# Hyena filter spectra: the first-row bias correction moved to the GpSimd queue, and the last attention output store moved into the spectra block

A Trainium2 kernel in raw Bass, reviewed for correctness before it was run.

## The reference

~~~python
import math
import jax
import jax.numpy as jnp
from jax import lax
import numpy as np
D_MODEL = 1024
BATCH = 1
SEQ = 1024
DEPTH = 1
GRID_W = 64
CTX_LEN = 256
N_HEADS = 8
N_KV_HEADS = 2
HEAD_DIM = 64
GROUP = N_HEADS // N_KV_HEADS
ATTN_W = N_HEADS * HEAD_DIM
KV_W = N_KV_HEADS * HEAD_DIM
WINDOW = 128
BLOCK = 128
HYENA_W = D_MODEL // 2
HYENA_ORDER = 2
FILTER_BANDS = 16
FILTER_EMB = 1 + 2 * FILTER_BANDS
FILTER_HIDDEN = 64
DECAY_TARGET = 1e-2
FAST_DECAY_PCT = 0.3
SLOW_DECAY_PCT = 1.5
ROPE_BASE = 10000.0
AXIS_ROT = HEAD_DIM // 2
N_EXPERTS = 16
EC_CAPACITY = 2
D_FF = 2048
N_BRANCHES = 2
EPS = 1e-6
NEG = -1e30
OFF_Q = 3 * HYENA_W
OFF_K = OFF_Q + ATTN_W
OFF_V = OFF_K + KV_W
OFF_G = OFF_V + KV_W
IN_W = OFF_G + N_BRANCHES * D_MODEL
kernel_name = 'hybrid_hyena_swa_ec_dit_layer'
def _rms(x, g):
    xf = x.astype(jnp.float32)
    y = xf * lax.rsqrt(jnp.mean(xf * xf, axis=-1, keepdims=True) + EPS)
    return (y * g.astype(jnp.float32)).astype(x.dtype)
def _short_conv(u, w, b):
    L = u.shape[1]
    up = jnp.pad(u, ((0, 0), (1, 1), (0, 0)))
    return up[:, :L] * w[0] + up[:, 1:L + 1] * w[1] + up[:, 2:] * w[2] + b
def _hyena_filters(L, fw1, fb1, fw2, fb2, fw3, fb3, ffreq, fout):
    f32 = jnp.float32
    t = jnp.linspace(0.0, 1.0, L, dtype=f32)[:, None]
    w = 2.0 * math.pi * jnp.arange(L, dtype=f32)[:, None] / L
    fr = jnp.linspace(1e-4, FILTER_BANDS - 1, FILTER_BANDS, dtype=f32)[None, :]
    feat = jnp.concatenate([t, jnp.cos(fr * w), -jnp.sin(fr * w)], axis=-1)
    fq = ffreq.astype(f32)
    h = jnp.sin(fq * (feat @ fw1.astype(f32) + fb1.astype(f32)))
    h = jnp.sin(fq * (h @ fw2.astype(f32) + fb2.astype(f32)))
    h = jnp.sin(fq * (h @ fw3.astype(f32) + fb3.astype(f32)))
    h = (h @ fout.astype(f32)).reshape(L, HYENA_ORDER, 2, HYENA_W)
    min_decay = math.log(DECAY_TARGET) / SLOW_DECAY_PCT
    max_decay = math.log(DECAY_TARGET) / FAST_DECAY_PCT
    deltas = jnp.linspace(min_decay, max_decay, HYENA_W, dtype=f32)
    decay = jnp.exp(-t * jnp.abs(deltas))
    h = h * decay[:, None, None, :]
    k = jnp.concatenate([h[:, :, 0], jnp.zeros((1, HYENA_ORDER, HYENA_W), f32), h[:0:-1, :, 1]], axis=0)
    return jnp.fft.rfft(k, axis=0)
def _hyena(u, conv_w, conv_b, kf, hyena_bias):
    L = u.shape[1]
    z = _short_conv(u, conv_w, conv_b)
    v, x1, x2 = jnp.split(z, 3, axis=-1)
    y = v.astype(jnp.float32)
    for o, gate in enumerate((x1, x2)):
        yf = jnp.fft.rfft(y, n=2 * L, axis=1)
        y = jnp.fft.irfft(yf * kf[:, o], n=2 * L, axis=1)[:, :L] + hyena_bias[o].astype(jnp.float32) * y
        y = gate.astype(jnp.float32) * y
    return y.astype(u.dtype)
def _axial_rope(L):
    rows = L // GRID_W
    f32 = jnp.float32
    row = jnp.repeat(jnp.arange(rows, dtype=f32), GRID_W)
    col = jnp.tile(jnp.arange(GRID_W, dtype=f32), rows)
    inv = ROPE_BASE ** (-jnp.arange(0, AXIS_ROT, 2, dtype=f32) / AXIS_ROT)
    ang = jnp.concatenate([row[:, None] * inv, col[:, None] * inv], axis=-1)
    return jnp.cos(ang)[None, :, None, :], jnp.sin(ang)[None, :, None, :]
def _rope(x, cos, sin):
    xf = x.astype(jnp.float32)
    xe, xo = xf[..., 0::2], xf[..., 1::2]
    out = jnp.stack([xe * cos - xo * sin, xe * sin + xo * cos], axis=-1).reshape(x.shape)
    return out.astype(x.dtype)
def _window_attention(q, k, v, kc, vc, sink):
    B, L = q.shape[:2]
    nb = L // BLOCK
    nw = 3 * BLOCK
    nc = kc.shape[1]
    scale = HEAD_DIM ** -0.5
    qb = q.reshape(B, nb, BLOCK, N_KV_HEADS, GROUP, HEAD_DIM)
    def bands(t):
        tp = jnp.pad(t, ((0, 0), (BLOCK, BLOCK), (0, 0), (0, 0))).reshape(B, nb + 2, BLOCK, N_KV_HEADS, HEAD_DIM)
        return jnp.concatenate([tp[:, :-2], tp[:, 1:-1], tp[:, 2:]], axis=2)
    kw, vw = bands(k), bands(v)
    s_win = jnp.einsum('bnqhgd,bnkhd->bnhgqk', qb, kw).astype(jnp.float32) * scale
    rel = jnp.arange(nw)[None, :] - BLOCK - jnp.arange(BLOCK)[:, None]
    kpos = (jnp.arange(nb)[:, None] - 1) * BLOCK + jnp.arange(nw)[None, :]
    mask = (jnp.abs(rel) <= WINDOW)[None] & ((kpos >= 0) & (kpos < L))[:, None, :]
    s_win = jnp.where(mask[None, :, None, None], s_win, NEG)
    s_ctx = jnp.einsum('bnqhgd,bchd->bnhgqc', qb, kc).astype(jnp.float32) * scale
    snk = jnp.broadcast_to(sink.astype(jnp.float32).reshape(N_KV_HEADS, GROUP)[None, None, :, :, None, None],
                           s_win.shape[:-1] + (1,))
    p = jax.nn.softmax(jnp.concatenate([s_win, s_ctx, snk], axis=-1), axis=-1)
    o = (jnp.einsum('bnhgqk,bnkhd->bnqhgd', p[..., :nw].astype(v.dtype), vw)
         + jnp.einsum('bnhgqc,bchd->bnqhgd', p[..., nw:nw + nc].astype(v.dtype), vc))
    return o.reshape(B, L, ATTN_W)
def _ctx_attention(qc, kc, vc, sink):
    B, Lc = qc.shape[:2]
    q = qc.reshape(B, Lc, N_KV_HEADS, GROUP, HEAD_DIM)
    s = jnp.einsum('bqhgd,bkhd->bhgqk', q, kc).astype(jnp.float32) * (HEAD_DIM ** -0.5)
    snk = jnp.broadcast_to(sink.astype(jnp.float32).reshape(N_KV_HEADS, GROUP)[None, :, :, None, None],
                           s.shape[:-1] + (1,))
    p = jax.nn.softmax(jnp.concatenate([s, snk], axis=-1), axis=-1)
    o = jnp.einsum('bhgqk,bkhd->bqhgd', p[..., :Lc].astype(vc.dtype), vc)
    return o.reshape(B, Lc, ATTN_W)
def _merge(y_a, y_b, gate_logits, w_branch_a, w_branch_b, w_out):
    ga, gb = jnp.split(jax.nn.sigmoid(gate_logits), 2, axis=-1)
    return (ga * (y_a @ w_branch_a) + gb * (y_b @ w_branch_b)) @ w_out
def _expert_choice(h, router, w_gate, w_up, w_down):
    B, L, D = h.shape
    cap = EC_CAPACITY * L // N_EXPERTS
    aff = jax.nn.softmax((h @ router).astype(jnp.float32), axis=-1)
    g, idx = lax.top_k(jnp.swapaxes(aff, 1, 2), cap)
    idx_flat = idx.reshape(B, N_EXPERTS * cap)
    bidx = jnp.arange(B)[:, None]
    xin = h[bidx, idx_flat].reshape(B, N_EXPERTS, cap, D)
    a = jnp.einsum('becd,edf->becf', xin, w_gate)
    b = jnp.einsum('becd,edf->becf', xin, w_up)
    y = jnp.einsum('becf,efd->becd', jax.nn.silu(a) * b, w_down)
    y = (y * g[..., None].astype(y.dtype)).reshape(B, N_EXPERTS * cap, D)
    return jnp.zeros_like(h).at[bidx, idx_flat].add(y)
def _layer(x, ctx, mod_x, mod_c, norm1, norm2, w_in, conv_w, conv_b, filt, hyena_bias,
           q_norm, k_norm, attn_sink, w_branch_a, w_branch_b, w_out, router, w_gate, w_up, w_down,
           update_ctx):
    B, L, _ = x.shape
    Lc = ctx.shape[1]
    sh1, sc1, g1, sh2, sc2, g2 = jnp.split(mod_x, 6, axis=-1)
    ch1, cc1, cg1, ch2, cc2, cg2 = jnp.split(mod_c, 6, axis=-1)
    hc = _rms(ctx, norm1) * (1 + cc1) + ch1
    if update_ctx:
        zc = hc @ w_in
        kvc = zc[..., OFF_K:OFF_G]
    else:
        kvc = hc @ w_in[:, OFF_K:OFF_G]
    kc = _rms(kvc[..., :KV_W].reshape(B, Lc, N_KV_HEADS, HEAD_DIM), k_norm)
    vc = kvc[..., KV_W:].reshape(B, Lc, N_KV_HEADS, HEAD_DIM)
    hx = _rms(x, norm1) * (1 + sc1) + sh1
    zx = hx @ w_in
    y_a = _hyena(zx[..., :OFF_Q], conv_w, conv_b, _hyena_filters(L, *filt), hyena_bias)
    cos, sin = _axial_rope(L)
    q = _rope(_rms(zx[..., OFF_Q:OFF_K].reshape(B, L, N_HEADS, HEAD_DIM), q_norm), cos, sin)
    k = _rope(_rms(zx[..., OFF_K:OFF_V].reshape(B, L, N_KV_HEADS, HEAD_DIM), k_norm), cos, sin)
    v = zx[..., OFF_V:OFF_G].reshape(B, L, N_KV_HEADS, HEAD_DIM)
    y_b = _window_attention(q, k, v, kc, vc, attn_sink)
    x_new = x + g1 * _merge(y_a, y_b, zx[..., OFF_G:], w_branch_a, w_branch_b, w_out)
    hx2 = _rms(x_new, norm2) * (1 + sc2) + sh2
    x_new = x_new + g2 * _expert_choice(hx2, router, w_gate, w_up, w_down)
    ctx_new = ctx
    if update_ctx:
        y_ac = _hyena(zc[..., :OFF_Q], conv_w, conv_b, _hyena_filters(Lc, *filt), hyena_bias)
        qc = _rms(zc[..., OFF_Q:OFF_K].reshape(B, Lc, N_HEADS, HEAD_DIM), q_norm)
        y_bc = _ctx_attention(qc, kc, vc, attn_sink)
        ctx_new = ctx + cg1 * _merge(y_ac, y_bc, zc[..., OFF_G:], w_branch_a, w_branch_b, w_out)
        hc2 = _rms(ctx_new, norm2) * (1 + cc2) + ch2
        ctx_new = ctx_new + cg2 * _expert_choice(hc2, router, w_gate, w_up, w_down)
    return x_new, ctx_new
def setup_inputs(seed: int = 0) -> dict:
    key = jax.random.key(seed)
    ks = jax.random.split(key, 32)
    f32 = jnp.float32
    D = D_MODEL
    def nrm(k, shape, scale):
        return jax.random.normal(k, shape, f32) * scale
    return {
        'x': nrm(ks[0], (BATCH, SEQ, D), 1.0),
        'c': nrm(ks[1], (BATCH, D), 1.0),
        'ctx': nrm(ks[2], (BATCH, CTX_LEN, D), 1.0),
        'c_ctx': nrm(ks[3], (D,), 1.0),
        'ada_w': nrm(ks[4], (DEPTH, D, 6 * D), 0.5 * D ** -0.5),
        'ada_b': nrm(ks[5], (DEPTH, 6 * D), 0.02),
        'norm1': 1.0 + nrm(ks[6], (DEPTH, D), 0.02),
        'norm2': 1.0 + nrm(ks[7], (DEPTH, D), 0.02),
        'w_in': nrm(ks[8], (DEPTH, D, IN_W), D ** -0.5),
        'conv_w': nrm(ks[9], (DEPTH, 3, 3 * HYENA_W), 3 ** -0.5),
        'conv_b': nrm(ks[10], (DEPTH, 3 * HYENA_W), 0.02),
        'filt_w1': nrm(ks[11], (DEPTH, FILTER_EMB, FILTER_HIDDEN), FILTER_EMB ** -0.5),
        'filt_b1': nrm(ks[12], (DEPTH, FILTER_HIDDEN), 0.02),
        'filt_w2': nrm(ks[13], (DEPTH, FILTER_HIDDEN, FILTER_HIDDEN), FILTER_HIDDEN ** -0.5),
        'filt_b2': nrm(ks[14], (DEPTH, FILTER_HIDDEN), 0.02),
        'filt_w3': nrm(ks[15], (DEPTH, FILTER_HIDDEN, FILTER_HIDDEN), FILTER_HIDDEN ** -0.5),
        'filt_b3': nrm(ks[16], (DEPTH, FILTER_HIDDEN), 0.02),
        'filt_freq': 1.0 + nrm(ks[17], (DEPTH, FILTER_HIDDEN), 0.02),
        'filt_out': nrm(ks[18], (DEPTH, FILTER_HIDDEN, HYENA_ORDER * 2 * HYENA_W), 0.05 * FILTER_HIDDEN ** -0.5),
        'hyena_bias': nrm(ks[19], (DEPTH, HYENA_ORDER, HYENA_W), 0.5),
        'q_norm': 1.0 + nrm(ks[20], (DEPTH, HEAD_DIM), 0.02),
        'k_norm': 1.0 + nrm(ks[21], (DEPTH, HEAD_DIM), 0.02),
        'attn_sink': nrm(ks[22], (DEPTH, N_HEADS), 0.5),
        'w_branch_a': nrm(ks[23], (DEPTH, HYENA_W, D), HYENA_W ** -0.5),
        'w_branch_b': nrm(ks[24], (DEPTH, ATTN_W, D), ATTN_W ** -0.5),
        'w_out': nrm(ks[25], (DEPTH, D, D), D ** -0.5),
        'router': nrm(ks[26], (DEPTH, D, N_EXPERTS), D ** -0.5),
        'w_gate': nrm(ks[27], (DEPTH, N_EXPERTS, D, D_FF), D ** -0.5),
        'w_up': nrm(ks[28], (DEPTH, N_EXPERTS, D, D_FF), D ** -0.5),
        'w_down': nrm(ks[29], (DEPTH, N_EXPERTS, D_FF, D), D_FF ** -0.5),
    }
def reference(x, c, ctx, c_ctx, ada_w, ada_b, norm1, norm2, w_in, conv_w, conv_b,
              filt_w1, filt_b1, filt_w2, filt_b2, filt_w3, filt_b3, filt_freq, filt_out,
              hyena_bias, q_norm, k_norm, attn_sink, w_branch_a, w_branch_b, w_out,
              router, w_gate, w_up, w_down):
    for l in range(DEPTH):
        mod_x = (jax.nn.silu(c) @ ada_w[l] + ada_b[l])[:, None, :]
        mod_c = (jax.nn.silu(c_ctx) @ ada_w[l] + ada_b[l])[None, None, :]
        filt = (filt_w1[l], filt_b1[l], filt_w2[l], filt_b2[l], filt_w3[l], filt_b3[l], filt_freq[l], filt_out[l])
        x, ctx = _layer(x, ctx, mod_x, mod_c, norm1[l], norm2[l], w_in[l], conv_w[l], conv_b[l], filt,
                        hyena_bias[l], q_norm[l], k_norm[l], attn_sink[l], w_branch_a[l], w_branch_b[l],
                        w_out[l], router[l], w_gate[l], w_up[l], w_down[l], l < DEPTH - 1)
    return x
_drawn_inputs = setup_inputs
def setup_inputs(seed=0):
    import zlib
    import numpy as np
    out = dict(_drawn_inputs(seed))
    spreads = {}
    factors = {'ctx': 5.868,
     'ada_b': 3.804,
     'norm1': 8.0,
     'norm2': 28.031,
     'conv_b': 8.0,
     'filt_b1': 6.303,
     'filt_b2': 5.316,
     'filt_b3': 4.033,
     'filt_freq': 8.0,
     'q_norm': 64.0,
     'k_norm': 64.0,
     'attn_sink': 8.0}
    for name, (base, spread) in spreads.items():
        noise = np.random.default_rng([zlib.crc32(name.encode()), seed]).standard_normal(out[name].shape)
        drawn = base * np.exp(spread * noise) if base else spread * noise
        out[name] = jnp.asarray(drawn.astype(out[name].dtype))
    for name, factor in factors.items():
        out[name] = (out[name] * factor).astype(out[name].dtype)
    return out
~~~

## The kernel before

This version passed the check below.

Parts that the change does not touch are left out, as marked.

~~~python
from contextlib import ExitStack
import numpy as np
import concourse.bass as bass
from concourse import mybir
P = 128
D = 1024
L = 1024
LC = 256
KD = D // P
NT = L // P
NTC = LC // P
NTA = NT + NTC
LA = L + LC
HY = 512
NCH = HY // P
HC = HY // 2
ORD = 2
LQ = L // 4
FC = LQ // P
NH = 8
NKV = 2
HD = 64
OFF_Q = 3 * HY
OFF_G = OFF_Q + NH * HD + 2 * NKV * HD
QKV = OFF_G - OFF_Q
NE = 16
CAP = 2 * L // NE
AFF = 32 + NE
FF = 2048
BANDS = 16
EMB = 1 + 2 * BANDS
FH = 64
EPS = 1e-6
TWO_PI = 2.0 * np.pi
PI_HI = 6.28125
PI_LO = TWO_PI - PI_HI
MAGIC = 1.5 * 2.0 ** 23
H2 = 2 * FH
NEG = -1e30
GRID_W = 64
NG = NH + NKV
GRP = NH // NKV
ROT = HD // 2
# ... lines 44 to 48 left out
ALU = mybir.AluOpType
ACT = mybir.ActivationFunctionType
AX = mybir.AxisListType.X
UW = 256
QKV_UNITS = QKV // UW
HY_UNITS = OFF_Q // UW
G_UNITS = 2 * D // UW
UNITS = QKV_UNITS + HY_UNITS + G_UNITS
FH2 = FF // D
HU = 4
GU = 2 * HU * FH2
EU = GU + FF // 256
RAW, PARTS = 12, 4
AHEAD = 3
TURNS = 6
TURN_AT = {8: 0, 9: 1, 16: 2, 17: 3, 19: 4, 20: 5}
# ... lines 65 to 70 left out
def shape_constants():
# ... lines 72 to 81 left out
    col = np.tile(np.arange(GRID_W, dtype=f), L // GRID_W)
# ... lines 83 to 102 left out
def build(nc, A, out):
    root = ExitStack()
    with root:
        taken = []
        def sem(name):
            taken.append(nc.alloc_semaphore(name=name))
# ... lines 109 to 113 left out
        def scope(stack):
            def sb(name, shape, dt=F32):
                return stack.enter_context(nc.sbuf_tensor(name, shape, dt))
            def ps(name, shape, dt=F32):
                return stack.enter_context(nc.psum_tensor(name, shape, dt))
# ... lines 119 to 121 left out
        g["z_dram"] = nc.dram_tensor("z_dram", [OFF_Q, L], F32).ap()
        g["gate_dram"] = nc.dram_tensor("gate_dram", [2 * D, L], F32).ap()
        g["yb_dram"] = nc.dram_tensor("yb_dram", [NH * HD, L], F32).ap()
        g["mb_dram"] = nc.dram_tensor("mb_dram", [D, L // 2], F32).ap()
        g["xn2_dram"] = nc.dram_tensor("xn2_dram", [L, D], F32).ap()
# ... lines 127 to 135 left out
        g["hid"] = right.enter_context(nc.sbuf_tensor("hid", [H2, L // 2], F32, side="right"))
        with ExitStack() as s12:
# ... lines 138 to 147 left out
            g["tf"] = right.enter_context(nc.sbuf_tensor("dft_in", [P, 10, FC, LQ], F32, side="right"))
            g["decay"] = filters.enter_context(nc.sbuf_tensor("decay_in", [P, NT, HY], F32, side="right"))
            g["fpm"] = filters.enter_context(nc.sbuf_tensor("fpm", [H2, ORD, 2, HY], F32, side="right"))
            g["y_out"] = filters.enter_context(nc.sbuf_tensor("y_out", [P, 2, 512], F32, side="right"))
            g["y_stored"] = [nc.alloc_semaphore(name=f"y_stored{i}") for i in range(2)]
            attention(g)
            give_back()
        with ExitStack() as s:
# ... lines 156 to 164 left out
            g["late"] = root.enter_context(nc.sbuf_tensor("late", [P, L], F32, side="right"))
            g["affT"] = g["late"][0:AFF, 0:L // 2]
            with ExitStack() as below:
                g["mT_hi"], g["mT_lo"] = (below.enter_context(nc.sbuf_tensor(n, [P, KD, L], F32R, side="right"))
                                          for n in ("mT_hi", "mT_lo"))
            g["ring"] = root.enter_context(nc.sbuf_tensor("ring", [P, RAW, 2048], F32, side="right"))
# ... lines 171 to 181 left out
def front(g):
# ... lines 183 to 185 left out
    GROUPS = [(h, k) for h in range(3) for k in range(KD)]
    SECTIONS = 2 * D // 512
    EARLY = 8
# ... lines 189 to 197 left out
    BANKS = 6
# ... lines 199 to 202 left out
    with ExitStack() as s:
# ... lines 204 to 269 left out
        NZ, NGT = 2 * HY_UNITS, 2 * G_UNITS
        ADA = 4 * D // UW
        GATES = QKV_UNITS + HY_UNITS
        ROWS_AT = UNITS - 2
# ... lines 274 to 276 left out
        with nc.Block() as block:
            @block.sync
            def _(sp):
# ... lines 280 to 339 left out
                for i in range(2):
                    sp.wait_ge(z_stored[i], 16 * (NZ // 2))
            @block.gpsimd
            def _(pool):
                pool.memset(ident[:], 0.0).then_inc(consts, 1)
# ... lines 345 to 351 left out
            def _(act):
# ... lines 353 to 407 left out
                for i, (h, k) in enumerate(GROUPS):
                    a, n = tokens(h)
                    if i % 2:
                        v = int(h == 2)
                        act.wait_ge(x_t, i + 1)
                        if i >= 3:
                            act.wait_ge(lo_ready, i - 2)
                        act.activation(hf[:, i % 3, :n], p_x[:, i % 3, :n], ACT.Identity, bias=mod[:, k, v:v + 1],
                                       scale=scale[:, k, v:v + 1]).then_inc(h_f_act, 1)
                        act.wait_ge(h_f_act, i // 2 + 1)
# ... lines 418 to 448 left out
            def _(dve):
# ... lines 450 to 460 left out
                def filter_layer(layer):
# ... lines 462 to 469 left out
                    dve.wait_ge(f_step, at + 2)
                    dve.tensor_scalar(kn[layer], kn[layer], -MAGIC, None, ALU.add).then_inc(f_step, 1)
                    dve.wait_ge(f_step, at + 3)
                    dve.scalar_tensor_tensor(out=un[layer], in0=kn[layer], scalar=-PI_HI, in1=un[layer], op0=ALU.mult, op1=ALU.add)\
# ... lines 474 to 482 left out
                def norm_tokens(a, b):
                    for t in range(a, b):
                        dve.tensor_scalar(x[:, t, :], x[:, t, :], r0[:, t:t + 1], None, ALU.mult).then_inc(xn_ready, 1)
                copy_section(0)
                copy_section(1)
# ... lines 488 to 537 left out
                def ada_part(m):
# ... lines 539 to 541 left out
                    a = acc[:, m % 2]
                    dve.tensor_scalar(a, ada2[:, 0, :], sil[:, 0, 0:1], None, ALU.mult).then_inc(acc_step, 1)
                    for k in range(1, KD):
                        dve.wait_ge(acc_step, (KD - 1) * m + k)
# ... lines 546 to 548 left out
                def head_squares(i):
                    a = 0 if i < NT else NH
                    w_ = (NG - a) * HD
                    src = qkv[:, i, HD * a:HD * NG]
                    if i:
                        dve.wait_ge(ssq_ready, i + 1)
                    dve.tensor_tensor(sq[:, 0:w_], src, src, ALU.mult).then_inc(sq_ready, 1)
                    dve.wait_ge(sq_ready, i + 1)
                    dve.tensor_reduce(ssq[:, i, a:NG], sq[:, 0:w_].rearrange("p (h d) -> p h d", d=HD), AX, ALU.add)\
                       .then_inc(ssq_ready, 1)
                rope_steps = 0
                def norm_heads(i):
                    nonlocal rope_steps
                    x = qkv[:, i, 0:NG * HD].rearrange("p (h d) -> p h d", d=HD)
                    r_ = rstd[:, i, :].unsqueeze(2).broadcast_to([P, NG, HD])
                    if i:
                        dve.wait_ge(qn_ready, i)
                    if i < NT:
                        def pairs(t, spec):
                            return t[:, 0:NH].rearrange(spec, s=NKV, g=GRP)
                        dve.tensor_tensor(pairs(xn, "p (g s) d -> p s g d"), pairs(x, "p (s g) d -> p s g d"),
                                          pairs(r_, "p (s g) d -> p s g d"), ALU.mult)
# ... lines 571 to 581 left out
                    s_ = sin[:, i, :].unsqueeze(1).broadcast_to([P, NG, ROT])
                    even, odd = xn[:, :, 0:HD:2], xn[:, :, 1:HD:2]
                    for r, a, b in zip(rope, (even, odd, even, odd), (c, s_, s_, c)):
                        dve.tensor_tensor(r, a, b, ALU.mult).then_inc(rope_step, 1)
                    rope_steps += 4
                    dve.wait_ge(rope_step, rope_steps)
                    dve.tensor_tensor(x[:, :, 0:HD:2], rope[0], rope[1], ALU.subtract)
                    dve.tensor_tensor(x[:, :, 1:HD:2], rope[2], rope[3], ALU.add).then_inc(qn_ready, 1)
                def gate_rows():
                    dve.wait_ge(sums_done, ADA)
# ... lines 592 to 612 left out
                for u in range(UNITS):
# ... lines 614 to 622 left out
                    if u == QKV_UNITS:
# ... lines 624 to 627 left out
                        dve.wait_ge(ssq_ready, NTA + 1)
                        dve.tensor_scalar(ssq[:], ssq[:], 1.0 / HD, EPS, ALU.mult, ALU.add).then_inc(q_step, 1)
                    if u == QKV_UNITS + 1:
                        inverse_root(dve, q_root, q_step, 1, ssq[:], root[:], rstd[:], tmp[:])
# ... lines 632 to 656 left out
            def _(pe):
# ... lines 658 to 663 left out
                def project(i):
# ... lines 665 to 674 left out
                    for k in range(KD):
                        if h is None:
                            mm = three(pe, pz[:, bank(i), 0:UW], h_hi[:, k, P * c:P * c + P], h_lo[:, k, P * c:P * c + P],
                                       hi[:, k, :], lo[:, k, :], k == 0, k == KD - 1)
# ... lines 679 to 741 left out
                    if 3 <= i < 3 + KD:
                        first_three(i - 3)
                    if i >= 12 and i % 2 == 0:
                        project((i - 6) // 2)
                for i in range(EARLY + 1, len(groups)):
                    project(i)
                    if i == EARLY + 4:
                        pe.wait_ge(sin_ready, 2)
                        pe.matmul(p_f[:], w3, hid[:], start=True, stop=True).then_inc(fz_ready, 1)
def inverse_root(dve, act_root, step, at, v, root, r, tmp, roots=1):
    dve.wait_ge(act_root, roots)
    dve.reciprocal(r, root).then_inc(step, 1)
    dve.wait_ge(step, at + 1)
    dve.tensor_tensor(tmp, r, r, ALU.mult).then_inc(step, 1)
    dve.wait_ge(step, at + 2)
    dve.tensor_tensor(tmp, tmp, v, ALU.mult).then_inc(step, 1)
    dve.wait_ge(step, at + 3)
    dve.tensor_scalar(tmp, tmp, -0.5, 1.5, ALU.mult, ALU.add).then_inc(step, 1)
    dve.wait_ge(step, at + 4)
    dve.tensor_tensor(r, r, tmp, ALU.mult).then_inc(step, 1)
    dve.wait_ge(step, at + 5)
def attention(g):
    nc, sem, A = g["nc"], g["sem"], g["A"]
    ident, qkv = g["ident"], g["qkv"]
    U = NT * NH
    SC = HD ** -0.5
    with ExitStack() as s:
        sb, ps = g["scope"](s)
        nsink = sb("nsink", [P, NKV, GRP])
        sinks = sb("sinks", [P, GRP, NKV])
        sel = sb("sel_in", [NH, GRP, P])
        qS = sb("qS", [P, 3, NKV, GRP, P], F32R)
        kS = sb("kS", [P, NKV, LA], F32R)
        k_lo = sb("k_lo", [P, NKV, LA], F32R)
        negI, m_prev, m_next = (sb(n, [P, P], BF16) for n in ("negI", "m_prev", "m_next"))
        mx, nm, rs = (sb(n, [P, U]) for n in ("mx", "nm", "rs"))
        es0, es, r = (sb(n, [P, 2, NH]) for n in ("es0", "es", "r_sum"))
        r_t = sb("r_t", [NH, 2, P])
        probs = sb("probs", [P, 3, 640])
        pT = sb("pT", [P, 2, NKV, 5, GRP, P])
        o_raw = sb("o_raw", [P, 512])
        yb = g["y_out"]
        fout, fpm = sb("fout", [H2, ORD, 2, HY]), g["fpm"]
        p_s = ps("p_s", [P, 2, 1024])
# ... lines 786 to 795 left out
        r_turned, r_copied, r_spread = sem("r_turned"), sem("r_copied"), sem("r_spread")
        y_stored = g["y_stored"]
        K_NEAR, K_MID, K_FAR = (NT, NT + 1, 0, 1), (2, 3, 4, 5), (6, 7)
        def blocks(n):
# ... lines 800 to 802 left out
        def rows(kv):
            return slice(HD * kv, HD * kv + HD)
        NEAR_JOB, MID_JOB, FAR_JOB = 1, 3, 4
        KEYS = {NEAR_JOB: (0, 512), MID_JOB: (512, 1024), FAR_JOB: (1024, LA)}
        KEYS_AT = {1: MID_JOB, 3: FAR_JOB}
        def values_bank(n):
            return p_w if n == NT - 1 else p_o
        def turn_at(n):
            return 1 if n else 4
        def q_job(n):
            return n + 4 if n else 2
        with nc.Block() as block:
            @block.sync
            def _(sp):
                sp.dma_start(nsink[:].rearrange("p k j -> p (k j)"), A["attn_sink"][0, :].partition_broadcast(P))\
                  .then_inc(small_in, 16)
                sp.dma_start(sel[:].rearrange("m j c -> m (j c)"), A["sel"]).then_inc(small_in, 16)
                for i in range(2):
                    sp.wait_ge(g["g_stored"][i], 16 * G_UNITS)
                for h in range(2):
                    sp.dma_start(fout[FH * h:FH * h + FH].rearrange("h a b c -> h (a b c)"), A["filt_out"][0])\
                      .then_inc(fout_in, 16)
                sp.dma_start(g["decay"][:].rearrange("p t n -> p (t n)"), A["decay"]).then_inc(early_in, 16)
                sp.dma_start(g["tf"][:].rearrange("p m c n -> p (m c n)"), A["dft"]).then_inc(early_in, 16)
                for n in range(NT):
                    sp.wait_ge(yb_ready, n + 1)
                    for kv in range(NKV):
                        dst = g["yb_dram"][HD * GRP * kv:HD * GRP * (kv + 1), P * n:P * n + P]
                        sp.dma_start(dst.rearrange("(j d) t -> d j t", d=HD),
                                     yb[HD * kv:HD * kv + HD, n % 2].rearrange("d (j t) -> d j t", j=GRP))\
                          .then_inc(y_stored[n % 2], 16)
                sp.wait_ge(early_in, 32)
            @block.gpsimd
            def _(pool):
                pool.memset(negI[:], 0.0).then_inc(mask_step, 1)
                pool.memset(m_prev[:], 0.0).then_inc(mask_step, 1)
                pool.memset(m_next[:], 0.0).then_inc(mask_step, 1)
                pool.wait_ge(mask_step, 3)
                pool.affine_select(out=negI[:], in_=negI[:], compare_op=ALU.not_equal, fill=NEG, base=0,
                                   pattern=[[-1, P]], channel_multiplier=1).then_inc(masks, 1)
                pool.affine_select(out=m_prev[:], in_=m_prev[:], compare_op=ALU.is_ge, fill=1.0, base=0,
                                   pattern=[[1, P]], channel_multiplier=-1).then_inc(masks, 1)
                pool.affine_select(out=m_next[:], in_=m_next[:], compare_op=ALU.is_ge, fill=1.0, base=0,
                                   pattern=[[-1, P]], channel_multiplier=1).then_inc(masks, 1)
                pool.wait_ge(fout_in, 32)
                for z, op in ((0, ALU.add), (1, ALU.subtract)):
                    pool.tensor_tensor(fpm[:, :, z, :], fout[:, :, 0, :], fout[:, :, 1, :], op).then_inc(fpm_ready, 1)
                pool.wait_ge(fpm_ready, 2)
            @block.scalar
            def _(act):
                def q_high(n, bank):
                    act.wait_ge(qk_turned, q_job(n))
                    if n >= 3:
                        act.wait_ge(s_done, NH * (n - 2))
                    for kv in range(NKV):
                        ins = act.activation(qS[rows(kv), n % 3, kv].rearrange("p j t -> p (j t)"), bank[rows(kv), :],
                                             ACT.Copy)
                    ins.then_inc(qk_hi, 1)
                def k_high(job, src):
                    a, b = KEYS[job]
                    act.wait_ge(qk_turned, job)
                    for kv in range(NKV):
                        ins = act.activation(kS[rows(kv), kv, a:b], src[rows(kv), 0:b - a], ACT.Copy)
                    ins.then_inc(qk_hi, 1)
                def k_beside(job):
                    a, b = KEYS[job]
                    act.wait_ge(qk_hi, job)
                    for kv in range(NKV):
                        ins = act.activation(kS[rows(1 - kv), kv, a:b], kS[rows(kv), kv, a:b].bitcast(F32), ACT.Copy)
                    ins.then_inc(k_both, 1)
                k_high(NEAR_JOB, p_q)
                q_high(0, p_o)
                k_beside(NEAR_JOB)
                def context_copy(u):
                    n, h = divmod(u, NH)
                    j, kv = divmod(h, NKV)
                    act.wait_ge(c_turned, u + 1)
                    if n >= 2 and h == 0:
# ... lines 881 to 891 left out
                for u in range(U):
# ... lines 893 to 895 left out
                    if u >= 3:
                        act.wait_ge(w_turned, u - 2)
                        act.wait_ge(c_turned, u - 2)
                    act.activation(probs[:, u % 3, 0:768 - a], p_s[:, u % 2, a:768], ACT.Exp, bias=nm[:, u:u + 1],
                                   scale=SC, accum_out=rs[:, u:u + 1]).then_inc(exp_ready, 1)
                    if u:
# ... lines 902 to 915 left out
            def _(dve):
                def q_low(n, bank):
                    dve.wait_ge(qk_hi, q_job(n))
                    for kv in range(NKV):
                        ins = dve.tensor_tensor(qS[rows(1 - kv), n % 3, kv].rearrange("p j t -> p (j t)"), bank[rows(kv), :],
                                                qS[rows(kv), n % 3, kv].rearrange("p j t -> p (j t)").bitcast(F32),
                                                ALU.subtract)
                    ins.then_inc(qk_lo, 1)
                def k_low(job, src):
                    a, b = KEYS[job]
                    dve.wait_ge(qk_hi, job)
                    for kv in range(NKV):
                        ins = dve.tensor_tensor(k_lo[rows(kv), kv, a:b], src[rows(kv), 0:b - a],
                                                kS[rows(kv), kv, a:b].bitcast(F32), ALU.subtract)
                    ins.then_inc(qk_lo, 1)
                def shift(u):
                    n, h = divmod(u, NH)
                    j, kv = divmod(h, NKV)
                    dve.wait_ge(s_done, u + 1)
                    dve.reduce_max(mx[:, u:u + 1], p_s[:, u % 2, first_column(n):768], AX).then_inc(max_ready, 1)
# ... lines 936 to 938 left out
                def window_copy(u):
                    n, h = divmod(u, NH)
                    j, kv = divmod(h, NKV)
                    c = len(blocks(n))
                    dve.wait_ge(w_turned, u + 1)
# ... lines 944 to 966 left out
                def divide(n):
                    dve.wait_ge(r_spread, n + 1)
                    dve.wait_ge(o_copied, n + 1)
                    if n >= 2:
                        dve.wait_ge(y_stored[n % 2], 32 * (n // 2))
                    dve.tensor_tensor(yb[:, n % 2], o_raw[:], p_o[:], ALU.mult).then_inc(yb_ready, 1)
                for kv in range(NKV):
                    dve.tensor_scalar(k_lo[rows(1 - kv), kv], g["ones"][rows(1 - kv), 0:1].to_broadcast([HD, LA]), 0.0, None,
                                      ALU.mult).then_inc(k_zero, 1)
                k_low(NEAR_JOB, p_q)
                q_low(0, p_o)
                dve.wait_ge(small_in, 32)
                dve.tensor_scalar(sinks[:], nsink[:].rearrange("p k j -> p j k"), -1.0, None, ALU.mult)\
                   .then_inc(sinks_ready, 1)
                dve.wait_ge(sinks_ready, 1)
# ... lines 982 to 1005 left out
            def _(pe):
                def turn_q(n, bank):
                    for j in range(GRP):
                        mm = pe.transpose(bank[:, P * j:P * j + P], qkv[:, n, P * j:P * j + P], ident[:])
                    mm.then_inc(qk_turned, 1)
                def turn_k(tiles, bank):
                    for i, t in enumerate(tiles):
                        mm = pe.transpose(bank[:, P * i:P * i + P], qkv[:, t, HD * NH:HD * NG], ident[:])
                    mm.then_inc(qk_turned, 1)
                def fill(count):
# ... lines 1016 to 1020 left out
                pe.wait_ge(masks, 3)
                pe.wait_ge(k_zero, NKV)
                def scores(u):
                    n, h = divmod(u, NH)
                    j, kv = divmod(h, NKV)
                    b, a, out = blocks(n), first_column(n), p_s[:, u % 2]
                    both = qS[:, n % 3, kv, j, :]
# ... lines 1028 to 1055 left out
                def values(n, part):
# ... lines 1057 to 1069 left out
                    i, t = tiles[part]
                    for kv in range(NKV):
                        v = HD * (NG + kv)
                        mm = pe.matmul(values_bank(n)[HD * kv:HD * kv + HD, :], qkv[:, t, v:v + HD],
                                       pT[:, n % 2, kv, i].rearrange("p j t -> p (j t)"),
                                       start=part == 0, stop=part == len(tiles) - 1)
# ... lines 1076 to 1083 left out
                def spread(n):
                    pe.wait_ge(r_copied, n + 1)
                    pe.wait_ge(o_copied, n + 1)
                    for j in range(GRP):
                        mm = pe.matmul(p_o[:, P * j:P * j + P], sel[:, j, :], r_t[:, n % 2], start=True, stop=True)
                    mm.then_inc(r_spread, 1)
# ... lines 1090 to 1119 left out
def hyena(g, right, filters):
    with right, ExitStack() as outer:
        sbo, _ = g["scope"](outer)
        KS = sbo("kspec", [P, 2 * ORD, FC, 2, 4, HC])
# ... lines 1124 to 1131 left out
def spectra(g, KS, ti):
    nc, sem, A = g["nc"], g["sem"], g["A"]
    hid, fpm, decay, tf, ya = g["hid"], g["fpm"], g["decay"], g["tf"], g["ya"]
    SETS = 2 * ORD
    with ExitStack() as s:
        sb, ps = g["scope"](s)
        pm = sb("pm", [P, 2, NT, 2, HC])
        bias, row0 = sb("bias_in", [1, 2, HC]), sb("row0", [1, HC])
        cp = sb("k_cp", [P, 2, 2, HC])
        half = sb("k_half", [P, 2, 2, 2, HC])
        pj = ps("p_k", [P, 4, 2, 512])
        bias_in = [sem(f"bias_in{i}") for i in range(2)]
        v_in = sem("v_in")
        job, freed = sem("k_job"), sem("k_freed")
        row_step, pm_ready = sem("row_step"), sem("pm_ready")
        cp_ready, half_ready, ks_ready = sem("k_cp_ready"), sem("k_half_ready"), sem("ks_ready")
        Q = (0, 2, 1, 3)
        def filter_job(i, q):
            return 8 * i - 4 * (i > 0) + Q.index(q)
        def spectrum_job(i, c, odd):
            return 8 * (i + 1) - 4 * (i == SETS - 1) + 2 * c + odd
        def pm_at(i):
            return pm[:, i % 2]
        with nc.Block() as block:
            @block.sync
            def _(sp):
                def load_bias(i):
                    sp.dma_start(bias[:, i % 2], A["hyena_bias"][0, i // 2, HC * (i % 2):HC * (i % 2) + HC].unsqueeze(0))\
                      .then_inc(bias_in[i % 2], 16)
                load_bias(0)
                load_bias(1)
                sp.dma_start(ya[:], g["z_dram"][0:HY, :].rearrange("(c p) t -> p c t", p=P)).then_inc(v_in, 16)
                sp.dma_start(ti[:].rearrange("p m c n -> p (m c n)"), A["idft"]).then_inc(v_in, 16)
                for i in range(2, SETS):
                    sp.wait_ge(pm_ready, 4 * (i - 2) + 1)
                    load_bias(i)
                sp.wait_ge(v_in, 32)
                for i in range(2):
                    sp.wait_ge(g["y_stored"][i], 32 * (NT // 2))
            @block.tensor
            def _(pe):
                def filters(i):
                    o, ch = i // 2, HC * (i % 2)
                    for q in range(2):
                        n = filter_job(i, q)
                        if n >= 4:
                            pe.wait_ge(freed, n - 2)
                        for h in range(FC):
                            at = 2 * P * q + P * h
                            for half_ in range(2):
                                rows = slice(FH * half_, FH * half_ + FH)
                                b = pj[:, (n + half_) % 4, h].rearrange("p (z n) -> p z n", z=2)
                                mm = pe.matmul(b, hid[rows, at:at + P], fpm[rows, o, :, ch:ch + HC], start=True, stop=True)
                                if h == FC - 1:
                                    mm.then_inc(job, 1)
                def spectrum(i):
                    pe.wait_ge(pm_ready, 4 * (i + 1))
                    p, m = ([pm_at(i)[:, FC * q:FC * q + FC, z] for q in range(4)] for z in range(2))
                    for c in range(FC):
                        n = spectrum_job(i, c, 0)
                        pe.wait_ge(freed, n - 3)
                        b = pj[:, n % 4].rearrange("p b (z n) -> p b z n", z=2)
                        class_sum(pe, b[:, 0, 0], tf[:, 0], p[0], c)
                        class_sum(pe, b[:, 0, 1], tf[:, 5], m[2], c)
                        class_sum(pe, b[:, 1, 0], tf[:, 4], p[2], c)
                        class_sum(pe, b[:, 1, 1], tf[:, 1], m[0], c).then_inc(job, 1)
                        n = spectrum_job(i, c, 1)
                        pe.wait_ge(freed, n - 3)
                        b = pj[:, n % 4].rearrange("p b (z n) -> p b z n", z=2)
                        class_sum(pe, b[:, 0, 0], tf[:, 2], p[1], c, last=False)
                        class_sum(pe, b[:, 0, 0], tf[:, 6], p[3], c, first=False)
                        class_sum(pe, b[:, 0, 1], tf[:, 3], m[1], c, last=False)
                        class_sum(pe, b[:, 0, 1], tf[:, 7], m[3], c, first=False)
                        class_sum(pe, b[:, 1, 0], tf[:, 3], p[1], c, last=False)
                        class_sum(pe, b[:, 1, 0], tf[:, 9], p[3], c, first=False)
                        class_sum(pe, b[:, 1, 1], tf[:, 2], m[1], c, last=False)
                        class_sum(pe, b[:, 1, 1], tf[:, 8], m[3], c, first=False).then_inc(job, 1)
                filters(0)
                filters(1)
                for i in range(SETS):
                    spectrum(i)
                    if i + 2 < SETS:
                        filters(i + 2)
            @block.scalar
            def _(act):
                for i in range(SETS):
                    for c in range(FC):
                        k, n = FC * i + c, spectrum_job(i, c, 0)
                        act.wait_ge(job, n + 1)
                        if k >= 2:
                            act.wait_ge(freed, spectrum_job(i - 1, c, 0) + 1)
                        act.activation(cp[:, k % 2].rearrange("p z n -> p (z n)"), pj[:, n % 4, 0], ACT.Copy)\
                           .then_inc(cp_ready, 1)
            @block.vector
            def _(dve):
                def filters(i):
                    ch = HC * (i % 2)
                    if i >= 2:
                        dve.wait_ge(job, spectrum_job(i - 2, FC - 1, 1) + 1)
                    for q in Q:
                        n = filter_job(i, q)
                        out = pm_at(i)[:, FC * q:FC * q + FC]
                        dve.wait_ge(job, n + 1)
                        ins = dve.tensor_tensor(out, pj[:, n % 4].rearrange("p h (z n) -> p h z n", z=2),
                                                decay[:, FC * q:FC * q + FC, ch:ch + HC].unsqueeze(2)
                                                .broadcast_to([P, FC, 2, HC]), ALU.mult).then_inc(freed, 1)
                        if q == 0:
                            first = pm_at(i)[0:1, 0]
                            dve.wait_ge(freed, n + 1)
                            dve.tensor_tensor(row0[:], first[:, 0], first[:, 1], ALU.add).then_inc(row_step, 1)
                            dve.wait_ge(row_step, 2 * i + 1)
                            dve.wait_ge(bias_in[i % 2], 16 * (i // 2 + 1))
                            dve.scalar_tensor_tensor(out=row0[:], in0=bias[:, i % 2], scalar=2.0 / L, in1=row0[:],
                                                     op0=ALU.mult, op1=ALU.add).then_inc(row_step, 1)
                            dve.wait_ge(row_step, 2 * i + 2)
                            ins = dve.tensor_scalar(first[:, 0], row0[:], 0.5, None, ALU.mult)
                            ins.then_inc(pm_ready, 1)
                        else:
                            dve.wait_ge(freed, n + 1)
                            dve.sem_inc(pm_ready, 1)
                def spectrum(i):
                    for c in range(FC):
                        k = FC * i + c
                        if k >= 2:
                            dve.wait_ge(ks_ready, k - 1)
                        n = spectrum_job(i, c, 0)
                        dve.wait_ge(cp_ready, k + 1)
                        other = pj[:, n % 4, 1].rearrange("p (z n) -> p z n", z=2)
                        dve.tensor_tensor(half[:, k % 2, 0], cp[:, k % 2], other, ALU.add).then_inc(half_ready, 1)
                        dve.tensor_tensor(half[:, k % 2, 1], cp[:, k % 2], other, ALU.subtract).then_inc(freed, 1)
                        n = spectrum_job(i, c, 1)
                        dve.wait_ge(half_ready, k + 1)
                        dve.wait_ge(freed, n)
                        dve.wait_ge(job, n + 1)
                        odd = pj[:, n % 4].rearrange("p a (z n) -> p a z n", z=2)
                        k4 = KS[:, i, c].rearrange("p z (a b) n -> p b a z n", b=2)
                        dve.tensor_tensor(k4[:, 0], half[:, k % 2], odd, ALU.add).then_inc(ks_ready, 1)
                        dve.tensor_tensor(k4[:, 1], half[:, k % 2], odd, ALU.subtract).then_inc(freed, 1)
                filters(0)
                filters(1)
                for i in range(SETS):
                    spectrum(i)
                    if i + 2 < SETS:
                        filters(i + 2)
                dve.wait_ge(ks_ready, SETS * FC)
                dve.wait_ge(freed, 8 * SETS)
def convolve(g, KS, ti):
    nc, sem, A = g["nc"], g["sem"], g["A"]
    ident, ya, tf = g["ident"], g["ya"], g["tf"]
    SETS = 2 * ORD
    N = SETS * FC
    with ExitStack() as s:
# ... lines 1284 to 1308 left out
        with nc.Block() as block:
            @block.sync
            def _(sp):
# ... lines 1312 to 1325 left out
                load_columns(1)
                sp.dma_start(y2[:], g["yb_dram"][:, 0:512].rearrange("(c p) t -> p c t", p=P)).then_inc(y2_in, 16)
                load_gate(0)
                load_columns(2)
# ... lines 1330 to 1332 left out
                load_columns(5)
                load_merge_input(0, g["yb"], g["yb_dram"])
                load_gate(2)
                load_columns(6)
# ... lines 1337 to 1467 left out
            def _(dve):
# ... lines 1469 to 1471 left out
                def spectral(k):
                    nonlocal steps
                    i, c = divmod(k, FC)
                    KR, KI = KS[:, i, c, 0], KS[:, i, c, 1]
# ... lines 1476 to 1522 left out
                for k in range(N):
                    spectral(k)
                    if k >= 2 and k % FC == 0:
                        gating(k // FC - 1)
                gating(SETS - 1)
                dve.wait_ge(gated, 2 * SETS)
def merge(g):
    nc, sem, A = g["nc"], g["sem"], g["A"]
    ident, mod, A2, ring = g["ident"], g["mod"], g["A2"], g["ring"]
    ya, yb, wa, wb = g["ya"], g["yb"], g["wa"], g["wb"]
    mT_hi, mT_lo, wo_hi, wo_lo = g["mT_hi"], g["mT_lo"], g["wo_hi"], g["wo_lo"]
    wo = ring[:, 0:4].rearrange("p s n -> p (s n)").rearrange("p (k n) -> p k n", n=D)
    XB = 2
    with ExitStack() as s:
# ... lines 1537 to 1567 left out
        M = 2 * KD
        NO = KD
# ... lines 1570 to 1581 left out
        with nc.Block() as block:
# ... lines 1583 to 1616 left out
            def _(pe):
# ... lines 1618 to 1630 left out
                for kind, t in jobs:
                    if kind == "m":
                        h, j = divmod(t, KD)
                        if t >= 4:
                            pe.wait_ge(read, t - 3)
                        for br, (w, y) in enumerate(((wa, ya), (wb, yb))[:h + 1]):
                            for c in range(NCH):
                                mm = pe.matmul(pj[:, t % 4, br], w[:, c, P * j:P * j + P], y[:, c, half(h)],
# ... lines 1639 to 1701 left out
            def _(dve):
# ... lines 1703 to 1736 left out
                def new_rows(t):
# ... lines 1738 to 1750 left out
                    if t >= 2:
                        dve.wait_ge(xn_stored[t % 2], 16 * (t // 2))
                        dve.wait_ge(job, n_job[("h", t - 2)])
                    dve.tensor_scalar(xn[:, t % 2, :], xt, rs[:, c], None, ALU.mult).then_inc(xn_ready, 1)
                def modulated(t):
                    dve.wait_ge(job, n_job[("h", t)])
# ... lines 1757 to 1798 left out
def experts(g):
# ... lines 1800 to 1803 left out
    with ExitStack() as s:
# ... lines 1805 to 1840 left out
        with nc.Block() as block:
# ... lines 1842 to 1884 left out
            def _(act):
                def high_part(e, i, before=None):
                    act.wait_ge(raw_in[i % RAW], 16 * (EU // RAW * e + i // RAW + 1))
                    if not before:
                        act.wait_ge(unit_done, EU * e + i - PARTS + 1)
                    act.activation(r_hi[:, i % PARTS], ring[:, i % RAW], ACT.Copy).then_inc(hi_ready, 1)
                def turn_x(e, q, n, bank):
                    act.wait_ge(turn, n + 1)
                    for k in range(4):
                        ins = act.activation(xf[:, q, k, :], p_t[:, bank, P * k:P * k + P], ACT.Identity,
                                             bias=mod[:, 24 + 4 * q + k, 0:1], scale=A2[:, 4 * q + k:4 * q + k + 1])
                    ins.then_inc(turn_f, 1)
                    act.wait_ge(turn_f, 2 * e + q + 1)
                    act.activation(x_hi[:, 4 * q:4 * q + 4, :], xf[:, q], ACT.Copy).then_inc(turn_hi, 1)
# ... lines 1899 to 2095 left out
INPUTS = ["x", "c", "ctx", "c_ctx", "ada_w", "ada_b", "norm1", "norm2", "w_in", "conv_w", "conv_b", "filt_w1",
          "filt_b1", "filt_w2", "filt_b2", "filt_w3", "filt_b3", "filt_freq", "filt_out", "hyena_bias", "q_norm",
          "k_norm", "attn_sink", "w_branch_a", "w_branch_b", "w_out", "router", "w_gate", "w_up", "w_down"]
def kernel(**inputs):
# ... lines 2100 to 2104 left out
    A = {n[3:]: nc.dram_tensor(n, a.shape, mybir.dt.from_np(a.dtype), kind="ExternalInput").ap()
         for n, a in arrays.items()}
    out = nc.dram_tensor("out_x", (1, L, D), F32, kind="ExternalOutput").ap()
# ... lines 2108 to 2111 left out
~~~

## The change

The change shortens two serial stretches around the filter-spectrum phase. The small fix-up of the first filter row (its two entries added, plus the scaled Hyena bias, halved) moves from the vector queue to GpSimd, so the vector engine only scales filters by the decay and assembles spectra. The store of the last attention block moves behind the attention block's end, so the spectra phase can start without waiting for it to be issued. TensorE and the bias reloads now wait on `row_step`, which counts four GpSimd steps per set.

~~~diff
--- before.py
+++ after.py
@@ -759,8 +759,14 @@
     dve.tensor_scalar(tmp, tmp, -0.5, 1.5, ALU.mult, ALU.add).then_inc(step, 1)
     dve.wait_ge(step, at + 4)
     dve.tensor_tensor(r, r, tmp, ALU.mult).then_inc(step, 1)
     dve.wait_ge(step, at + 5)
+def store_outputs(sp, g, n):
+    for kv in range(NKV):
+        dst = g["yb_dram"][HD * GRP * kv:HD * GRP * (kv + 1), P * n:P * n + P]
+        sp.dma_start(dst.rearrange("(j d) t -> d j t", d=HD),
+                     g["y_out"][HD * kv:HD * kv + HD, n % 2].rearrange("d (j t) -> d j t", j=GRP))\
+          .then_inc(g["y_stored"][n % 2], 16)
 def attention(g):
     nc, sem, A = g["nc"], g["sem"], g["A"]
     ident, qkv = g["ident"], g["qkv"]
     U = NT * NH
@@ -823,15 +829,11 @@
                     sp.dma_start(fout[FH * h:FH * h + FH].rearrange("h a b c -> h (a b c)"), A["filt_out"][0])\
                       .then_inc(fout_in, 16)
                 sp.dma_start(g["decay"][:].rearrange("p t n -> p (t n)"), A["decay"]).then_inc(early_in, 16)
                 sp.dma_start(g["tf"][:].rearrange("p m c n -> p (m c n)"), A["dft"]).then_inc(early_in, 16)
-                for n in range(NT):
+                for n in range(NT - 1):
                     sp.wait_ge(yb_ready, n + 1)
-                    for kv in range(NKV):
-                        dst = g["yb_dram"][HD * GRP * kv:HD * GRP * (kv + 1), P * n:P * n + P]
-                        sp.dma_start(dst.rearrange("(j d) t -> d j t", d=HD),
-                                     yb[HD * kv:HD * kv + HD, n % 2].rearrange("d (j t) -> d j t", j=GRP))\
-                          .then_inc(y_stored[n % 2], 16)
+                    store_outputs(sp, g, n)
                 sp.wait_ge(early_in, 32)
             @block.gpsimd
             def _(pool):
                 pool.memset(negI[:], 0.0).then_inc(mask_step, 1)
@@ -1159,12 +1161,13 @@
                     sp.dma_start(bias[:, i % 2], A["hyena_bias"][0, i // 2, HC * (i % 2):HC * (i % 2) + HC].unsqueeze(0))\
                       .then_inc(bias_in[i % 2], 16)
                 load_bias(0)
                 load_bias(1)
+                store_outputs(sp, g, NT - 1)
                 sp.dma_start(ya[:], g["z_dram"][0:HY, :].rearrange("(c p) t -> p c t", p=P)).then_inc(v_in, 16)
                 sp.dma_start(ti[:].rearrange("p m c n -> p (m c n)"), A["idft"]).then_inc(v_in, 16)
                 for i in range(2, SETS):
-                    sp.wait_ge(pm_ready, 4 * (i - 2) + 1)
+                    sp.wait_ge(row_step, 4 * (i - 1))
                     load_bias(i)
                 sp.wait_ge(v_in, 32)
                 for i in range(2):
                     sp.wait_ge(g["y_stored"][i], 32 * (NT // 2))
@@ -1185,8 +1188,9 @@
                                 if h == FC - 1:
                                     mm.then_inc(job, 1)
                 def spectrum(i):
                     pe.wait_ge(pm_ready, 4 * (i + 1))
+                    pe.wait_ge(row_step, 4 * (i + 1))
                     p, m = ([pm_at(i)[:, FC * q:FC * q + FC, z] for q in range(4)] for z in range(2))
                     for c in range(FC):
                         n = spectrum_job(i, c, 0)
                         pe.wait_ge(freed, n - 3)
@@ -1211,8 +1215,20 @@
                 for i in range(SETS):
                     spectrum(i)
                     if i + 2 < SETS:
                         filters(i + 2)
+            @block.gpsimd
+            def _(pool):
+                for i in range(SETS):
+                    first = pm_at(i)[0:1, 0]
+                    pool.wait_ge(pm_ready, 4 * i + 1)
+                    pool.wait_ge(bias_in[i % 2], 16 * (i // 2 + 1))
+                    pool.tensor_tensor(row0[:], first[:, 0], first[:, 1], ALU.add).then_inc(row_step, 1)
+                    pool.tensor_scalar(bias[:, i % 2], bias[:, i % 2], 2.0 / L, None, ALU.mult).then_inc(row_step, 1)
+                    pool.wait_ge(row_step, 4 * i + 2)
+                    pool.tensor_tensor(row0[:], bias[:, i % 2], row0[:], ALU.add).then_inc(row_step, 1)
+                    pool.wait_ge(row_step, 4 * i + 3)
+                    pool.tensor_scalar(first[:, 0], row0[:], 0.5, None, ALU.mult).then_inc(row_step, 1)
             @block.scalar
             def _(act):
                 for i in range(SETS):
                     for c in range(FC):
@@ -1234,22 +1250,10 @@
                         dve.wait_ge(job, n + 1)
                         ins = dve.tensor_tensor(out, pj[:, n % 4].rearrange("p h (z n) -> p h z n", z=2),
                                                 decay[:, FC * q:FC * q + FC, ch:ch + HC].unsqueeze(2)
                                                 .broadcast_to([P, FC, 2, HC]), ALU.mult).then_inc(freed, 1)
-                        if q == 0:
-                            first = pm_at(i)[0:1, 0]
-                            dve.wait_ge(freed, n + 1)
-                            dve.tensor_tensor(row0[:], first[:, 0], first[:, 1], ALU.add).then_inc(row_step, 1)
-                            dve.wait_ge(row_step, 2 * i + 1)
-                            dve.wait_ge(bias_in[i % 2], 16 * (i // 2 + 1))
-                            dve.scalar_tensor_tensor(out=row0[:], in0=bias[:, i % 2], scalar=2.0 / L, in1=row0[:],
-                                                     op0=ALU.mult, op1=ALU.add).then_inc(row_step, 1)
-                            dve.wait_ge(row_step, 2 * i + 2)
-                            ins = dve.tensor_scalar(first[:, 0], row0[:], 0.5, None, ALU.mult)
-                            ins.then_inc(pm_ready, 1)
-                        else:
-                            dve.wait_ge(freed, n + 1)
-                            dve.sem_inc(pm_ready, 1)
+                        dve.wait_ge(freed, n + 1)
+                        dve.sem_inc(pm_ready, 1)
                 def spectrum(i):
                     for c in range(FC):
                         k = FC * i + c
                         if k >= 2:
~~~

## The check

The check is the build for the chip, then a run in the instruction-level simulator with its race detector on. The run must end, and the outputs must be finite and agree with the reference within bounds. The ways it can end:

A. it passes
B. a data race: two accesses to the same memory (SBUF, PSUM or DRAM) that nothing orders, a PSUM bank conflict among them
C. a semaphore race: a wait that different increments can meet, or an increment or clear that is not ordered with a wait and can change what the wait sees
D. deadlock or hang: instructions wait on each other for ever, whether the build finds the cycle, the simulator stops, or the run times out
E. NaN or inf turns up in an output or on the way
F. wrong values: finite, but they differ from the reference by more than the check allows
G. a read of memory that was never written or still holds another tile's data, or an access out of bounds
H. the build refuses the kernel: no space, an operand or instruction that the hardware rules do not allow, or a check of the builder such as low-precision accumulation
I. the chip stops the program with an error

## The review, before the run

**Counts.** SETS = 4 and FC = 2. `pm_ready` gets one `sem_inc` per quarter, so 4 per set and 16 in all. Q starts with 0, so `pool.wait_ge(pm_ready, 4 * i + 1)` means that quarter 0 of set i has landed, because DVE first waits `freed` at n + 1. `row_step` gets four increments per set. TensorE waits 4, 8, 12, 16, which is the end of each set's fix-up. These counts are right.

**pm.** GpSimd rewrites `pm_at(i)[0:1, 0]`, and TensorE reads it after both `pm_ready` and `row_step` reach 4(i+1). DVE reuses the slot for set i+2 only after the last `job` of spectrum i, which is behind that `row_step` wait. DVE's other quarters write different bytes. Safe.

**bias.** The scaling is now in place, and a reload must follow the steps of set i-2's fix-up that use `bias`. `sp.wait_ge(row_step, 4 * (i - 1))` gives 4 for i=2 and 8 for i=3, which is correct. `bias_in[i % 2]` reaches 16 and then 32. The second load is issued only after GpSimd has met the first wait, so no wait can be met by the wrong DMA.

**Deadlock.** GpSimd set 2 needs load 2, which needs `row_step` 4 from set 0. Set 3 needs load 3, which needs `row_step` 8 from set 1. TensorE's `filters(1)` does not need `row_step`. There is no cycle.

**Numerics and operands.** The result is still 0.5·(bias·2/L + f0 + f1). All operands are fp32 in SBUF on partition 0, none in PSUM. `tensor_scalar` and `tensor_tensor` replace the fused form. Fine.

**y_stored.** Each semaphore still gets four blocks × 32 = 128. The wait at the end of spectra is unchanged, and `y_out` lives that long. Fine.

**row0, the least trusted place.** There is one `row0` for all sets. The last step of set i, `pool.tensor_scalar(first[:, 0], row0[:], 0.5, ...)`, reads it and raises `row_step` to 4i+4. The first step of set i+1 overwrites it.

Between them GpSimd waits only for `pm_ready` at 4i+5 and for `bias_in`; neither implies `row_step` 4i+4:
- For set 1, `pm_ready` 5 comes from DVE's `filters(1)`, which depends on nothing from GpSimd, and load 1 was issued at the start.
- For set 2, both `filters(2)` and load 2 trace back to `row_step` 4, while set 1's read ends at 8.
- For set 3, both trace back to 8, while set 2's read ends at 12.

No semaphore orders this write after that read; only queue order does. The old DVE code was covered because the `freed` waits of quarters 2, 1 and 3 stood between the two.

The rest of the kernel does guard this pattern on one engine. `head_squares` waits `ssq_ready` before rewriting `sq`, and `norm_heads` waits `qn_ready` before rewriting the rope buffers. Physically the pair is probably benign: both are on partition 0, so one Q7 core, and DVE's four long products leave time. A detector that works by semaphore order would still report it.

**y_out across blocks.** SP used to wait `yb_ready` up to 8; it now stops at 7. The eighth `divide` writes `yb[:, 1]`, and the moved DMA reads it in the next block with no wait. Only the end of the attention block and what `give_back()` does after it can order the two.

Other phases do not rely on the block end alone in places: see `pool.wait_ge(fpm_ready, 2)` and `dve.wait_ge(freed, 8 * SETS)`. If the block end drains every engine and no engine goes on before all have drained, the store is ordered, since the Trainium skill's PSUM page says a drain waits until the engine is idle. If it does not, this store, `p_o` and `o_raw` are ordered only if `give_back()` does it, and `give_back()` may meet a late increment.

Two orderings that semaphores used to provide are gone, and no visible wait replaces either. A pass needs the detector to accept both queue order for write-after-read and the block end or `give_back()` as completion.

Chances: A 39, B 48, C 6, D 2, E 0.5, F 1.5, G 1, H 1.5, I 0.5.

Forecast: B.

## The result

The version failed with a data race.

~~~text
RaceCondition: Single-core race (core 0)
WRITE(row0) without proper synchronization with prior op READ(row0) which is Pool instruction #23, but this WRITE is only synchronized with Pool instructions through #22.
Prior Instruction I-6318 :  PL TensorScalarPtr wait:S[row_step]>=3 out=[dt.float32@pm_set:[[8192, 1], [1, 256]]] in=[dt.float32@row0_set:[[256, 1], [1, 256]], 0.5] op0=AluOpType.mult reverse0=False op1=AluOpType.bypass reverse1=False apply_transpose=False is_tensor_scalar_addr=False is_scalar_tensor_tensor=False is_tensor_tensor_scan=False negate_second_output=False  update:S[row_step]++1
Current Instruction I-6321 :  PL TensorTensor wait:S[bias_in1]>=16 out=[dt.float32@row0_set:[[256, 1], [1, 256]]] in=[dt.float32@pm_set+4096:[[8192, 1], [1, 256]], dt.float32@pm_set+4352:[[8192, 1], [1, 256]]] op=AluOpType.add  update:S[row_step]++1
~~~

## The repair

A later version passed the same check. Against the failing version:

~~~diff
--- before.py
+++ after.py
@@ -1216,18 +1216,20 @@
                     spectrum(i)
                     if i + 2 < SETS:
                         filters(i + 2)
             @block.gpsimd
             def _(pool):
                 for i in range(SETS):
                     first = pm_at(i)[0:1, 0]
                     pool.wait_ge(pm_ready, 4 * i + 1)
                     pool.wait_ge(bias_in[i % 2], 16 * (i // 2 + 1))
+                    if i:
+                        pool.wait_ge(row_step, 4 * i)
                     pool.tensor_tensor(row0[:], first[:, 0], first[:, 1], ALU.add).then_inc(row_step, 1)
                     pool.tensor_scalar(bias[:, i % 2], bias[:, i % 2], 2.0 / L, None, ALU.mult).then_inc(row_step, 1)
                     pool.wait_ge(row_step, 4 * i + 2)
                     pool.tensor_tensor(row0[:], bias[:, i % 2], row0[:], ALU.add).then_inc(row_step, 1)
                     pool.wait_ge(row_step, 4 * i + 3)
                     pool.tensor_scalar(first[:, 0], row0[:], 0.5, None, ALU.mult).then_inc(row_step, 1)
             @block.scalar
             def _(act):
                 for i in range(SETS):
~~~

## Why

**The fault.** `row0` is a single `[1, HC]` buffer that all four sets share. In set i the last GpSimd step reads it:

`pool.tensor_scalar(first[:, 0], row0[:], 0.5, None, ALU.mult).then_inc(row_step, 1)`

In set i+1 the first step overwrites it:

`pool.tensor_tensor(row0[:], first[:, 0], first[:, 1], ALU.add).then_inc(row_step, 1)`

The read signals its end by raising `row_step` to 4(i+1). TensorE waits for that value before `spectrum(i)`, but GpSimd never waits for it before the overwrite. The two waits in front of the overwrite are on `pm_ready` and `bias_in`.

**Which trip the tool names.** The prior instruction waits `S[row_step]>=3`, and 4·i + 3 = 3 gives set 0. The current instruction waits `S[bias_in1]>=16`. The odd semaphore at 16 is set 1, since set 3 would wait for 32. Its inputs at `pm_set+4096` agree, because one slot of `pm` holds 8·2·256 = 4096 elements.

**Why nothing orders the pair.** For set 1 GpSimd needs `pm_ready` at 5. That comes from DVE's `filters(1)`, which follows `filters(0)` and waits only for TensorE jobs and its own `freed`. Neither depends on `row_step`.

`load_bias(1)` is issued at the start of the block, so `bias_in[1]` carries nothing about GpSimd either. The last thing GpSimd has waited for about itself is `row_step` 3, the end of the third step. The read is the fourth step. This matches "only synchronized with Pool instructions through #22" against a read at #23.

By the code, the same gap stands at the next two trips. Set 2's inputs trace back to `row_step` 4 while set 1's read ends at 8. Set 3's trace back to 8 while set 2's read ends at 12. The tool reported only the first pair.

**Why the earlier version passed.** There DVE did the fix-up in quarter 0. It then ran the products of quarters 2, 1 and 3 and waited on `freed` for each before it touched `row0` again. Waiting for later instructions of the same engine most likely covered the earlier read. Moving the steps to GpSimd took those waits away, because GpSimd has no other work between two sets.

**The repair.** It adds two lines before the overwrite:

`if i:`
`pool.wait_ge(row_step, 4 * i)`

Only GpSimd raises `row_step`, by four per set, and exactly 4i increments have been issued at that point. The wait can therefore be met only when set i-1's fourth step has completed. That covers all three trips, so it is a real ordering and not a silenced check. It cannot hang, because it waits only for GpSimd instructions earlier in the same queue whose own waits do not depend on it.

Set 0 has no earlier reader, hence `if i:`. The repair has no other line.

**What the repair leaves alone.** `store_outputs(sp, g, NT - 1)` still stands in the spectra block without a wait on `yb_ready` 8, and the repaired version passed. That store was therefore not a fault under this check. Whether the end of the attention block orders it, or a line left out above, is not settled. The in-place scaling of `bias`, the reload wait `4 * (i - 1)` and TensorE's `row_step` wait are also unchanged.

## On a chip

Harm on a chip looks unlikely: `row0` lies on one partition, and the Trainium skill's GPSIMD engine reference says that each Q7 core finishes its share of one instruction before it starts the next, so the same core reads and then writes. That page's measured hazard is a read of partitions which a different core wrote. No chip run is shown.

## The review in hindsight

The review was right in both letter and place. The deciding step was to list what each wait in front of the `row0` overwrite implies: "neither implies `row_step` 4i+4". For set 1 it traced `pm_ready` 5 to `filters(1)` and load 1 to the start of the block, which is the pair the tool names. It also compared this with the kernel's own habit of guarding such reuse on one engine, as `head_squares` does with `ssq_ready`.

Its second suspicion, the `y_out` store across blocks, did not hold under this check: the repaired version keeps that store as it was and passes. The support offered, "Other phases do not rely on the block end", shows only that some phases wait as well, not that the block end fails to order accesses. The review marked this as conditional, so the conclusion does not suffer, though part of the weight it gave to B rested there.

## What to carry to other kernels

When a short chain of steps moves to another engine, list the waits that stood between two uses of its scratch buffer on the old engine, since waits meant for other work may have ordered the reuse. On the new engine, for each overwrite of a single-buffered scratch, find a wait that implies the last reader of the previous trip has completed; a semaphore one short of that reader is not enough. This race detector did not accept queue order on GpSimd for a write after a read, even on one partition.
